# A change to a kernel

A Trainium2 kernel in raw Bass. Each change is traced through the code before it is run; then its result is given, and at the end why.

## The inputs

From the reference program:

~~~python
D_MODEL = 1024
BATCH = 1
SEQ = 256
DEPTH = 1
D_MIX = D_MODEL
D_S5 = D_MIX // 2
S5_GROUP = 16
N_S5_GROUPS = D_S5 // S5_GROUP
S5_STATE = 64
D_GDN = D_MIX - D_S5
GDN_HEAD_DIM = 128
N_GDN_HEADS = D_GDN // GDN_HEAD_DIM
CONV_WIDTH = 4
CHUNK = 64
D_IN = D_S5 + 4 * D_GDN + 2 * N_GDN_HEADS
N_EXPERT_GROUPS = 4
EXPERTS_PER_GROUP = 8
N_EXPERTS = N_EXPERT_GROUPS * EXPERTS_PER_GROUP
TOP_K_IN_GROUP = 2
D_EXPERT = D_MODEL // 4
N_MOD = 6
EPS = 1e-6
DEPTH_2 = 4
N_MIXERS = 3
N_A = (DEPTH_2 + 2) // 3
N_B = (DEPTH_2 + 1) // 3
N_C = DEPTH_2 // 3
D_FF = 2816
NEG_INF = -1e30
HEADS_A = 16
HEAD_DIM_A = D_MODEL // HEADS_A
LEFT_CHUNKS = 8
BAND = (LEFT_CHUNKS + 1) * CHUNK
REL_CLIP = 128
GMLP_CHUNK = 128
D_GATE = D_MODEL
GMLP_GROUPS = 8
GMLP_GROUP_DIM = D_GATE // GMLP_GROUPS
HEADS_C = 8
HEAD_DIM_C = D_MODEL // (2 * HEADS_C)
Q_BLOCK = 128
_drawn_inputs = setup_inputs
def setup_inputs(seed=0):
    out = dict(first_inputs(seed))
    for name, value in second_inputs(seed + 1).items():
        if name != "x":
            out[name + "_2"] = value
    return out
def setup_inputs(seed=0):
    import zlib
    import numpy as np
    out = dict(_drawn_inputs(seed))
    spreads = {}
    factors = {'norm1_g': 3.311,
     'lam_re': 64.0,
     's5_b_re': 4.045,
     's5_b_im': 2.887,
     's5_c_re': 3.217,
     's5_c_im': 3.653,
     'b_glu': 41.285,
     'gdn_norm_g': 3.7,
     'b_ln_g_2': 3.595,
     'b_ln_b_2': 3.162,
     'c_lambda_2': 2.888,
     'norm2_g': 5.974}
    for name, (base, spread) in spreads.items():
        noise = np.random.default_rng([zlib.crc32(name.encode()), seed]).standard_normal(out[name].shape)
        drawn = base * np.exp(spread * noise) if base else spread * noise
        out[name] = jnp.asarray(drawn.astype(out[name].dtype))
    for name, factor in factors.items():
        out[name] = (out[name] * factor).astype(out[name].dtype)
    return out
~~~

## The kernel

This version passes the check below. Parts that the changes do not touch are left out, as marked.

~~~python
import math
from contextlib import ExitStack
import numpy as np
import concourse.bass as bass
from concourse import mybir
F32 = mybir.dt.float32
F32R = mybir.dt.float32r
ALU = mybir.AluOpType
ACT = mybir.ActivationFunctionType
AX = mybir.AxisListType.X
P = 128
D = 1024
T = 256
KD = D // P
NT = T // P
EPS = 1e-6
N_EXPERTS = 32
N_GROUPS = 4
# ... lines 19 to 22 left out
LAYERS = 4
KINDS = [i % 3 for i in range(LAYERS)]
D_S5 = 512
CS5 = D_S5 // P
HEADS = 4
DK = 128
TH = HEADS * NT
# ... lines 30 to 35 left out
def _cols(spec):
# ... lines 37 to 39 left out
        at += n
# ... lines 41 to 47 stand in the diff
    i, j = np.arange(P)[:, None], np.arange(P)[None, :]
    mats = [i == j, i <= j, np.ones((P, P), bool), i + j == P - 1]
# ... lines 50 to 62 left out
class Plan:
# ... lines 64 to 66 left out
    def add(self, name, *counts):
# ... lines 68 to 79 left out
def build(nc, a, out):
    ctx = ExitStack()
    sems = {}
    def S(name):
        if name not in sems:
            sems[name] = ctx.enter_context(nc.semaphore(name))
        return sems[name]
    def sb(name, shape, dt=F32):
        return ctx.enter_context(nc.sbuf_tensor(name, shape, dt))
    with ctx:
# ... lines 90 to 95 left out
        act_lo = sb("act_lo", [P, KD, T], F32R)
# ... lines 97 to 100 left out
        scratch = sb("scratch", [P, 4096])
        junk = scratch[:, 0:1024]
        rows = scratch[:, 1024:3072].rearrange("p (s n) -> p s n", s=2)
# ... lines 104 to 111 left out
        diag = sb("diag", [P, NT, P])
        arena = sb("arena", [P, 16384])
        psum = ctx.enter_context(nc.psum_tensor("psum", [P, 8, 512], F32))
        acc = psum[:, 0:4, :]
        gu = psum[:, 4:8, :]
        def mat(name):
            return mats[:, MATS[name], :]
        def col(name, k=0, n=1):
            at = COLS[name][0] + k
            return cols[:, at:at + n]
        def area(block, n, blocks=1):
            return arena[:, 1024 * block:1024 * block + n]
        ident = mat("ident")
# ... lines 125 to 131 left out
        def load(sp, s, n, src):
            if not (isinstance(n, int) and n == 0):
                sp.wait_ge(lo_ready[s], n)
            k = src.shape[1]
            sp.dma_start(raw[s][:, :k * src.shape[2]].rearrange("p (k n) -> p k n", k=k), src).then_inc(raw_loaded[s], 16)
# ... lines 137 to 150 left out
        def proj_t(pe, s, bank, act_k=KD, m0=0, ms=2, k_cols=256, act_all=None):
            hi, lo = slab_views(s, 2048 // k_cols)
            for m in range(ms):
                for k in range(act_k):
                    if act_all and m == 0 and k == 4:
                        pe.wait_ge(S("act_lo"), act_all)
                    c = (m0 + m) * P
# ... lines 158 to 167 stand in the diff
                    last.then_inc(first_done, 1)
            return last
        ss_pre, ss_post = small[:, 0:2 * NT], small[:, 16:16 + 2 * NT]
        r_pre, r_post = small[:, 8:8 + NT], small[:, 24:24 + NT]
        HALF = D // 2
        def pre_act(act, n):
            for t in range(NT):
                for h in range(2):
                    if n == 0:
                        act.wait_ge(S("x_loaded"), 16)
# ... lines 178 to 189 left out
                    elif n > 2:
                        act.wait_ge(S("post_sums"), 2 * NT * (n - 2))
                    act.activation(junk[:, h * HALF:(h + 1) * HALF], x[:, t, h * HALF:(h + 1) * HALF], ACT.Square,
                                   scale=D ** -0.5, accum_out=ss_pre[:, 2 * t + h:2 * t + h + 1]).then_inc(S("pre_sums"), 1)
# ... lines 194 to 199 left out
        def rstd(pool, out_ap, in_ap, scale, eps, sem):
            power(pool, out_ap, pool.tensor_scalar(out_ap, in_ap, scale, eps, ALU.mult, ALU.add), sem)
        def rstd_of_halves(pool, out_ap, means, eps, sem):
            power(pool, out_ap, pool.tensor_scalar(out_ap, means[:, 0:1], means[:, 1:2], eps, ALU.add, ALU.add), sem)
        def pre_pool(pool, n):
# ... lines 205 to 228 stand in the diff
                for q, (t, b) in enumerate(quarters):
                    dve.wait_ge(S("transposed"), 2 * NT * n + q + 1)
                    for c in range(4):
                        k = 4 * b + c
                        last = dve.tensor_scalar(act_f[:, k, t * P:(t + 1) * P], gu[:, q, c * P:(c + 1) * P], scales(k), shifts(k),
                                                 ALU.mult, ALU.add)
                    last.then_inc(S("act_f"), 2)
            for q, (t, b) in enumerate(quarters):
                dve.wait_ge(S("act_hi"), 4 * n_act + q + 1)
                if shifts:
                    dve.tensor_tensor(act_quarter(act_lo, t, b), act_quarter(act_f, t, b), act_quarter(act_hi, t, b).bitcast(F32),
                                      ALU.subtract).then_inc(S("act_lo"), 1)
                else:
# ... lines 242 to 245 left out
                    last.then_inc(S("act_lo"), 1)
        def pre_hi_act(act, n, n_act, scales=None, n_f=None):
# ... lines 248 to 259 left out
        def split_dve(dve, n_act):
            for q in range(4):
                dve.wait_ge(S("act_hi"), 4 * n_act + q + 1)
                dve.tensor_tensor(act_lo[:, 2 * q:2 * q + 2, :], act_f[:, 2 * q:2 * q + 2, :],
                                  act_hi[:, 2 * q:2 * q + 2, :].bitcast(F32), ALU.subtract).then_inc(S("act_lo"), 1)
        def split_act(act, n_act, n_f):
            for q in range(4):
                act.wait_ge(S("act_f"), 8 * n_f + 2 * q + 2)
                act.activation(act_hi[:, 2 * q:2 * q + 2, :], act_f[:, 2 * q:2 * q + 2, :], ACT.Copy)\
# ... lines 269 to 274 stand in the diff
                ins.then_inc(S(name), 1)
                count[0] += 1
                eng.wait_ge(S(name), count[0])
# ... lines 278 to 280 left out
        def th_view(ap):
            return ap.rearrange("p (e n) -> p e n", n=P)
        def rep(ap, m):
            return ap.unsqueeze(1).to_broadcast([P, m, ap.shape[1]])
        def y_before(n):
            return 8 * (n // 3) + (0, 3, 5)[n % 3]
        def y_wait(eng, n, t, h):
            l, part = divmod(n, 3)
            if part == 1:
                if t:
                    eng.wait_ge(slab_used[1], PLAN.base[f"wo{l}"][1] + h + 1)
                else:
                    eng.wait_ge(S("y_ready"), y_before(n) + h + 1)
            elif t and h:
                eng.wait_ge(slab_used[GD], PLAN.base[f"ff{l}{'ab'[part // 2]}"][GD] + FF_STEPS)
            else:
                eng.wait_ge(S("y_ready"), y_before(n) + 2 * t + h + 1)
        def post_act(act, n, f):
            for t in range(NT):
                for h in range(2):
# ... lines 301 to 303 left out
                    if t:
                        act.wait_ge(S("post_sums"), 2 * NT * n + h + 1)
                    else:
                        act.wait_ge(S("pre_sums"), 2 * NT * (n + 3))
                    act.activation(junk[:, h * HALF:(h + 1) * HALF], acc[:, 2 * t + h, :], ACT.Square, scale=D ** -0.5 / f,
                                   accum_out=ss_post[:, 2 * t + h:2 * t + h + 1]).then_inc(S("post_sums"), 1)
        def post_pool(pool, n, f):
            for t in range(NT):
                pool.wait_ge(S("post_sums"), 2 * NT * n + 2 * t + 2)
                if n:
                    pool.wait_ge(S("x_half"), 2 * NT * (n - 1) + 2 * t + 2)
# ... lines 315 to 327 stand in the diff
                    dve.scalar_tensor_tensor(x[:, t, hs], xn(t)[:, hs], r_post[:, t:t + 1], x[:, t, hs], ALU.mult, ALU.add)\
# ... lines 329 to 418 left out
        def ff_down(pe, b, hb, i, first, last, n_post=None):
# ... lines 420 to 436 left out
        def ff_pe(pe, name, n, hb, n_act, n_post=None, gate=None):
# ... lines 438 to 448 left out
        def head_act(act, name, *which):
            for j in which or range(2):
                if name:
                    split_hi(act, *slab_at(name, j))
        def head_dve(dve, name, *which):
            for j in which or range(2):
                if name:
                    split_lo(dve, *slab_at(name, j))
# ... lines 457 to 459 left out
        def next_lo(dve, name, j, n):
            if j + 2 < n:
                split_lo(dve, *slab_at(name, j + 2))
# ... lines 463 to 468 left out
        def cols_pe(pe, name, n0, n1, kind, evac0, act0=None):
            def one(i, s, act_all=None):
                pe.wait_ge(lo_ready[s], i + (PLAN.base[name][s] + 1))
                pe.wait_ge(S("proj_evac"), i * 2 + (evac0 + s - 1))
# ... lines 473 to 478 left out
            if act0 is not None:
                pe.wait_ge(S("act_lo"), act0 + 3)
                one(first, 0, act0 + 4)
                one(first, 1)
                first += 1
            with pe.Fori(first, n1 // 2) as i:
# ... lines 485 to 495 stand in the diff
            for j in range(4):
                next_hi(act, name, j, 4)
            head_act(act, nxt, 0)
# ... lines 499 to 503 left out
        def tiny(n):
            at[0] += n
            return small[:, at[0] - n:at[0]]
        eps_col, one_col, warm = tiny(1), tiny(1), tiny(1)
# ... lines 508 to 515 left out
        N_ADA, ADA_FIRST = 6 * D // 256, 2 * D // 256
# ... lines 517 to 549 left out
            sem = S("proj_evac" if j < ADA_FIRST else "ada_evac")
# ... lines 551 to 561 left out
                done(dve.tensor_tensor(modc[:, q, :], modc[:, q, :], col("b_ada", q * KD, KD), ALU.add))
# ... lines 563 to 578 left out
        def s5_param_dve(dve, done):
# ... lines 580 to 593 left out
            dve.tensor_scalar(k_s, k_s, -1.0, math.pi / 2, ALU.mult, ALU.add).then_inc(S("s5_angle"), 1)
# ... lines 595 to 612 left out
        def s5_tables_pool(pool, done):
# ... lines 614 to 617 left out
            pool.memset(e_im[:, :, 0:1], 0.0)
# ... lines 619 to 624 stand in the diff
                    m2 = arena[:, 15360:15360 + 16 * n].rearrange("p (j t) -> p j t", j=16)
                    src, dst = slice(at0, at0 + n), slice(d + at0, d + at0 + n)
                    pool.tensor_tensor(m1, e_re[:, :, src], bc(wr, n), ALU.mult)
                    done(pool.tensor_tensor(m2, e_im[:, :, src], bc(wi, n), ALU.mult))
                    done(pool.tensor_tensor(e_re[:, :, dst], m1, m2, ALU.subtract))
# ... lines 630 to 664 left out
        def w_in_act(act):
            for j in range(10):
                s = j % 2
                cols_used(act, "w_in", j)
                bank = psum[:, 4 + s, :].rearrange("p (m t) -> p m t", m=2)
# ... lines 670 to 793 left out
        def column_sums(pe, out_ap, sq_ap, sem):
            n = sq_ap.shape[1] // P
            for e in range(n):
                last = pe.matmul(out_ap[:, e:e + 1], sq_ap[:, e * P:(e + 1) * P], mat("ones")[:, 0:1], start=True, stop=True)
            last.then_inc(sem, 1)
        def diagonals(dve, out_ap, cols_ap, sem):
            n = cols_ap.shape[1] // 2
            for i in range(2):
                dve.tensor_tensor(th_view(out_ap[:, i * n * P:(i + 1) * n * P]), rep(ident, n), bc(cols_ap[:, i * n:(i + 1) * n], P),
                                  ALU.mult).then_inc(sem, 1)
        def rows_of(pe, bank, diag_ap, diag_sem, before, sem):
            n = diag_ap.shape[1] // 512
            for i in range(n):
                if i % (n // 2) == 0:
                    pe.wait_ge(diag_sem, before + 1 + i // (n // 2))
                last = pe.matmul(psum[:, bank + i, :], mat("ones"), diag_ap[:, i * 512:(i + 1) * 512], start=True, stop=True)
            last.then_inc(sem, 1)
        def blk(b):
            return area(b, 1024)
        def tok_view(ap):
            return ap.rearrange("p (c t) -> p c t", t=T)
        sq, qk_diag = arena[:, 6 * 1024:8 * 1024], arena[:, 8 * 1024:10 * 1024]
        qk_r, o_r = tiny(16), tiny(8)
# ... lines 817 to 826 left out
        o_f, o_sq, o_diag = blk(12), blk(13), blk(6)
        def banks(b, n=2):
            return psum[:, b:b + n, :].rearrange("p b n -> p (b n)")
        def gdn_pe(pe):
# ... lines 831 to 837 stand in the diff
            for e in range(TH):
# ... lines 839 to 845 stand in the diff
            last.then_inc(S("beta_rows"), 1)
            ada_pe(pe, ADA_FIRST + 12)
            pe.wait_ge(S("kb"), 1)
            pe.wait_ge(S("diff"), 1)
            kn, qn, kb = (tok_view(b) for b in (blk(4), blk(3), kb_t))
# ... lines 851 to 906 left out
            for h in range(HEADS):
                o0, o1 = banks(2)[:, 2 * h * P:(2 * h + 1) * P], banks(2)[:, (2 * h + 1) * P:(2 * h + 2) * P]
                pe.matmul(o0, vn03[:, h, :], qk3[:, 2 * h, :], start=True, stop=True)
                pe.matmul(o1, s13[:, h, :], qd3[:, h, :], start=True, stop=False)
# ... lines 911 to 918 stand in the diff
                act.activation(qkv[i], qkv[i], ACT.Silu).then_inc(S("qkv"), 1)
            for i in range(2):
                act.wait_ge(S("qkv"), i + 1)
                act.activation(sq[:, i * 1024:(i + 1) * 1024], blk(3 + i), ACT.Square).then_inc(S("qk_sq"), 1)
            act.wait_ge(S("gate_in"), 1)
            act.activation(e_s, e_s, ACT.Exp, scale=-1.0).then_inc(S("gate_exp"), 1)
            act.activation(bg_s, bg_s, ACT.Exp, scale=-1.0).then_inc(S("gate_exp"), 1)
# ... lines 926 to 933 stand in the diff
# ... lines 934 to 940 left out
            act.activation(nkc, psum[:, 0, :], ACT.Copy, scale=-1.0).then_inc(S("kc_read"), 1)
# ... lines 942 to 947 left out
# ... lines 948 to 955 stand in the diff
            heads_v = [ap.rearrange("p (h t) -> p h t", h=HEADS) for ap in (g_s, bg_s)]
            done(dve.tensor_tensor(heads_v[0], a_v[:, 0:4, :], col("dt_bias", 0, TH).rearrange("p (h t) -> p h t", h=HEADS), ALU.add))
# ... lines 958 to 965 left out
            done(dve.tensor_tensor(sp_s, sp_s, e_s, ALU.add))
            done(dve.scalar_tensor_tensor(g_s, sp_s, -1.0, ea_s, ALU.mult, ALU.mult))
            dve.tensor_copy(th_view(g_b), bc(g_s, P)).then_inc(S("g_rows"), 1)
            dve.tensor_copy(th_view(beta_b), bc(beta_s, P)).then_inc(S("g_rows"), 1)
            ada_dve(dve, done, ADA_FIRST + 10)
# ... lines 971 to 980 stand in the diff
            dve.wait_ge(S("qk_normed"), 2)
            dve.tensor_tensor(kb_t, blk(4), banks(0), ALU.mult).then_inc(S("kb"), 1)
            ada_dve(dve, done, ADA_FIRST + 12)
# ... lines 984 to 993 left out
            done(dve.tensor_tensor(th_view(diff), th_view(diff), rep(mat("upto"), TH), ALU.mult))
            dve.wait_ge(S("kk_qk"), 1)
            dve.tensor_tensor(n_t, banks(2), diff, ALU.mult).then_inc(S("n_qk"), 1)
            dve.wait_ge(S("kk_qk"), 2)
            dve.tensor_tensor(qk_t, banks(4), diff, ALU.mult).then_inc(S("n_qk"), 1)
# ... lines 999 to 1008 left out
            dve.tensor_tensor(th_view(vb), th_view(banks(2)), bc(beta_s, P), ALU.mult).then_inc(S("nat_read"), 1)
            dve.tensor_copy(th_view(m_inv), rep(ident, TH))
            dve.tensor_copy(th_view(mt_inv), rep(ident, TH)).then_inc(S("inv_start"), 1)
# ... lines 1012 to 1014 left out
            for lv in range(LEVELS):
                for hf in range(2):
                    dve.wait_ge(S("inv_p"), 2 * lv + hf + 1)
                    dve.tensor_tensor(th_view(halves[hf][2]), th_view(psum[:, hf, :]), rep(mat(f"level{lv}"), 4), ALU.mult)\
                       .then_inc(S("inv_masked"), 1)
                for hf in range(2):
                    dve.wait_ge(S("inv_q"), 2 * lv + hf + 1)
                    dve.tensor_tensor(halves[hf][0], halves[hf][0], psum[:, 2 + hf, :], ALU.subtract)
# ... lines 1023 to 1033 stand in the diff
                   .then_inc(S("act_f"), 1)
# ... lines 1035 to 1055 left out
        def router_dve(dve, done):
# ... lines 1057 to 1088 left out
            for t in range(NT):
                dst = comb[:, t, :].rearrange("p (g e) -> p g e", g=N_GROUPS)
# ... lines 1091 to 1126 left out
        o2, sub_diag = arena[:, 14336:16384], arena[:, 0:2048]
        sub_r = tiny(16)
        def same_before(l):
            return KINDS[:l].count(KINDS[l])
        def n_proj(l):
            return 8 if KINDS[l] == 1 else 12
# ... lines 1133 to 1153 left out
        def cols_dve(dve, l):
            name = f"mix{l}"
            for j in range(n_proj(l)):
                next_lo(dve, name, j, n_proj(l))
            head_dve(dve, f"wo{l}")
# ... lines 1159 to 1177 left out
        def att_pe(pe, l):
# ... lines 1179 to 1181 left out
            def scores(g):
# ... lines 1183 to 1191 left out
                for hh in range(2):
                    h = 2 * g + hh
                    rs, c, bank = slice((h % 2) * 64, (h % 2 + 1) * 64), h // 2, 2 * (g % 2) + hh
                    bias = bias_a[(4 * n + g // 2) % 2][:, 2 * (g % 2) + hh, :]
# ... lines 1196 to 1209 left out
            def out_of(g):
# ... lines 1211 to 1216 left out
                for hh in range(2):
                    p0, p1 = pt_a[:, hh * SC:hh * SC + T], pt_a[:, hh * SC + T:(hh + 1) * SC]
                    if KINDS[l] == 0:
                        h = 2 * g + hh
                        dst, vs = psum[hh * 64:(hh + 1) * 64, 6 + g % 2, 0:T], slice(h * 64, (h + 1) * 64)
                    else:
                        dst, vs = psum[:, 6 + g % 2, 0:T], slice(g * P, (g + 1) * P)
# ... lines 1224 to 1227 left out
            if KINDS[l] == 2:
                pe.wait_ge(S("lam_prod"), 1)
                pe.matmul(psum[:, 7, 0:2], mat("ones"), lam_p, start=True, stop=True).then_inc(S("lam_sum"), 1)
# ... lines 1231 to 1233 left out
            for g in range(TURNS):
                if g + 2 < TURNS:
                    scores(g + 2)
                if g:
                    out_of(g - 1)
                turned(g)
            out_of(TURNS - 1)
# ... lines 1241 to 1248 stand in the diff
                act.wait_ge(S("lam_sum"), 1)
                act.activation(lam_e, psum[:, 7, 0:2], ACT.Exp).then_inc(S("lam_exp"), 1)
            def exps(g):
# ... lines 1252 to 1255 left out
                for i, ks in enumerate((slice(0, T), slice(T, SC))):
                    for hh in range(2):
                        e = 2 * i + hh
                        act.activation(prob_a[gt % 2][:, hh, ks], psum[:, 2 * (g % 2) + hh, ks], ACT.Exp, bias=mx_a[gt % 2][:, e:e + 1],
                                       accum_out=sum_a[gt % 2][:, e:e + 1]).then_inc(S("exp"), 1)
            def read_out(g):
# ... lines 1262 to 1265 left out
                else:
                    act.activation(act_f[:, g, :], o, ACT.Copy)
                    act.activation(o2[:, g * T:(g + 1) * T], o, ACT.Square).then_inc(S("att_read"), 1)
            exps(0)
            exps(1)
            for g in range(TURNS):
                act.wait_ge(S("pt_raw"), TURNS * n + g + 1)
                act.wait_ge(S("att_o"), TURNS * n + g)
                act.activation(pt_a, banks(4, 2)[:, 0:2 * SC], ACT.Copy).then_inc(S("pt"), 1)
                if g + 2 < TURNS:
                    exps(g + 2)
                if g:
# ... lines 1278 to 1285 stand in the diff
                lam = col("lam_c", 0, 4).rearrange("p (a b) -> p a b", b=2)
                dve.tensor_tensor(lam_p, lam[:, :, 0], lam[:, :, 1], ALU.mult).then_inc(S("lam_prod"), 1)
                done(dve.tensor_scalar(subg, col("subln"), 1.0 - LAMBDA_INIT, None, ALU.mult))
# ... lines 1289 to 1310 left out
            for g in range(TURNS):
                normalise(g)
# ... lines 1313 to 1382 stand in the diff
        def pre_cols(l, i):
            return lambda k: col("pre", (3 * l + i) * KD + k)
        def row_load(pool, r):
# ... lines 1386 to 1389 left out
            pool.dma_start(rows[:, r % 2, :], a["rows"][r:r + 1, :].to_broadcast([P, D])).then_inc(S(f"row_loaded{r % 2}"), 16)
# ... lines 1391 to 1396 stand in the diff
            sp.wait_ge(S("ada_used"), ADA_FIRST)
            load(sp, GD, PLAN.base["w_glu"][GD], a["w_glu"].rearrange("(k p) n -> p k n", p=P))
            w_out = lambda j: col_slab(a["w_out"], 256 * j)
            for j in range(ADA_FIRST, N_ADA):
                ada_load(sp, j)
            sp.wait_ge(S("ada_used"), N_ADA)
# ... lines 1403 to 1418 left out
            def layer_ff(l, half_ff):
                wi, wo = a[f"{half_ff}_w_in"], a[f"{half_ff}_w_out"]
# ... lines 1421 to 1434 left out
            for t in range(NT):
                sp.wait_ge(S("x_half"), 2 * NT * (3 * LAYERS - 1) + 2 * t + 2)
                sp.dma_start(out[t * P:(t + 1) * P, :], x[:, t, :]).then_inc(S("stored"), 16)
            sp.wait_ge(S("stored"), 32)
        @block.gpsimd
        def _(pool):
            done = steps(pool, "pool_order")
            pool.dma_start(wsmall[:, :, 0:36], a["w_router"].rearrange("(k p) n -> p k n", p=P)).then_inc(S("narrow_loaded"), 16)
# ... lines 1443 to 1449 stand in the diff
            row_load(pool, 1)
            final_pool(pool)
            pre_pool(pool, 2)
            for l in range(LAYERS):
# ... lines 1454 to 1466 left out
                if l < LAYERS - 1:
                    pre_pool(pool, 5 + 3 * l)
                    row_load(pool, 3 * l + 4)
        @block.scalar
# ... lines 1471 to 1477 stand in the diff
            s5_param_act(act)
# ... lines 1479 to 1516 left out
        def _(dve):
            done = steps(dve, "dve_order")
            dve.wait_ge(S("cols_loaded"), 16)
            dve.wait_ge(S("mats_loaded"), 16)
# ... lines 1521 to 1527 stand in the diff
            head_dve(dve, "w_in", 1)
            w_in_dve(dve, done)
            s5_dve(dve, done)
            gdn_dve(dve, done)
# ... lines 1532 to 1538 stand in the diff
            router_dve(dve, done)
            ff_dve(dve, "moe", N_EXPERTS, 0, "ff0a", gate_bank)
# ... lines 1541 to 1551 stand in the diff
                else:
                    cols_dve(dve, l)
                    att_dve(dve, l, done)
# ... lines 1555 to 1561 stand in the diff
                post_dve(dve, 3 * l + 2, 3 * l + 3)
        @block.tensor
        def _(pe):
# ... lines 1565 to 1576 left out
            for l in range(LAYERS):
                pre_pe(pe, 2 + 3 * l)
                ff_pe(pe, f"ff{l}a", FF_STEPS, ff_hb(l, 0), act_index(l, 0), 3 * l)
                pre_pe(pe, 3 + 3 * l)
                nt = 4 if KINDS[l] == 1 else 8
                cols_pe(pe, f"mix{l}", 0, nt, "t", proj_base(l), 4 * act_index(l, 1))
                cols_pe(pe, f"mix{l}", nt, nt + 4, "n", proj_base(l))
                if KINDS[l] == 1:
                    gmlp_pe(pe)
                else:
                    att_pe(pe, l)
                wo_pe(pe, f"wo{l}", act_index(l, 2), post=True)
                pre_pe(pe, 4 + 3 * l)
                ff_pe(pe, f"ff{l}b", FF_STEPS, ff_hb(l, 1), act_index(l, 3), 3 * l + 2)
def kernel(**inputs):
# ... lines 1592 to 1594 left out
    def chunks(row):
        return row.reshape(-1, P).T
# ... lines 1597 to 1615 left out
    parts = {
        "lam_re": states(v["lam_re"][0]), "lam_im": states(v["lam_im"][0]),
        "log_step": states(np.repeat(v["log_step"][0][:, None], 64, 1)),
        "s5_d": chunks(v["s5_d"][0]), "b_glu": chunks(v["b_glu"][0]),
        "conv_w": v["conv_w"][0].reshape(CONV, 12, P).transpose(2, 1, 0).reshape(P, -1),
        "norm1": chunks(v["norm1_g"][0]), "norm2": chunks(v["norm2_g"][0]), "pre": pre,
# ... lines 1622 to 1627 stand in the diff
    cols = np.zeros((P, NCOLS), np.float32)
# ... lines 1629 to 1631 left out
    rows = np.concatenate([v["normf_g"][None], v["norm_g_2"][:, [1, 3, 5], :].reshape(-1, D)], 0)
    arrays = {
        "x": v["x"][0], "w_ada": v["w_ada"][0], "b_ada": v["b_ada"], "w_in": v["w_in"][0], "w_glu": v["w_glu"][0],
        "w_out": v["w_out"][0], "w_router": np.concatenate([v["w_router_grp"][0], v["w_router_exp"][0]], 1),
# ... lines 1636 to 1642 stand in the diff
    }
# ... lines 1644 to 1653 left out
~~~

## The check

Each version is built for the chip and then run in the instruction-level simulator with its race detector on. The run must end, and the outputs must be finite and agree with the reference within bounds. A version can fail by a data race, a semaphore race, a deadlock, NaN or inf, wrong values, a read of memory that it has not written, or a refusal by the build. The simulator fills memory that was never written with NaN and refuses most reads of bytes that still belong to an earlier tile.

## Change 1, to the kernel above

~~~diff
--- before.py
+++ after.py
@@ -41,7 +41,7 @@
     return at
 NCOLS = _cols([("lam_re", 16), ("lam_im", 16), ("log_step", 16), ("s5_d", CS5), ("b_glu", CS5),
                ("conv_w", 12 * CONV), ("norm1", KD), ("norm2", KD), ("pre", LAYERS * 3 * KD), ("gdn_g", 1),
-               ("subln", 1), ("c", KD), ("dt_bias", TH), ("a_log", TH), ("lam_c", 4), ("b_ada", 4 * KD),
+               ("subln", 1), ("c", KD), ("dt_bias", TH), ("a_log", TH), ("lam_c", 4), ("b_ada", 4 * KD), ("ln_g", KD), ("ln_b", KD),
                ("c_re", S5_TILES * 32), ("c_im", S5_TILES * 32)])
 MATS = {name: i for i, name in enumerate(["ident", "upto", "ones", "flip"] + [f"level{k}" for k in range(LEVELS)])}
 def constants():
@@ -158,10 +158,12 @@
                     last = three(pe, psum[:, bank, m * T:(m + 1) * T], (hi[:, k, c:c + P], lo[:, k, c:c + P]),
                                  (act_hi[:, k, :], act_lo[:, k, :]), k == 0, k == act_k - 1)
             return last
-        def proj_n(pe, s, out_of, first_done=None):
+        def proj_n(pe, s, out_of, first_done=None, act0=None):
             hi, lo = slab_views(s, KD)
             for t in range(NT):
                 for k in range(KD):
+                    if act0 is not None and t == 0 and k % 2 == 0:
+                        pe.wait_ge(S("act_lo"), act0 + k // 2 + 1)
                     last = three(pe, out_of(t), (act_hi[:, k, t * P:(t + 1) * P], act_lo[:, k, t * P:(t + 1) * P]),
                                  (hi[:, k, :], lo[:, k, :]), k == 0, k == KD - 1)
                 if first_done and t == 0:
@@ -205,24 +207,24 @@
             for t in range(NT):
                 pool.wait_ge(S("pre_sums"), 2 * NT * n + 2 * t + 2)
                 if n:
-                    pool.wait_ge(S("diag"), NT * (n - 1) + t + 1)
+                    pool.wait_ge(S("normed"), 2 * NT * (n - 1) + 2 * t + 2)
                 rstd_of_halves(pool, r_pre[:, t:t + 1], ss_pre[:, 2 * t:2 * t + 2], EPS, S("pre_rstd"))
         def pre_pe(pe, n):
             for t in range(NT):
-                pe.wait_ge(S("diag"), NT * n + t + 1)
-                for k in range(KD):
-                    last = pe.matmul(gu[:, 2 * t + k // 4, (k % 4) * P:(k % 4 + 1) * P], x[:, t, k * P:(k + 1) * P], diag[:, t, :],
-                                     start=True, stop=True)
-                    if k % 4 == 3:
-                        last.then_inc(S("transposed"), 1)
+                for b in range(2):
+                    pe.wait_ge(S("normed"), 2 * NT * n + 2 * t + b + 1)
+                    for c in range(4):
+                        k = 4 * b + c
+                        last = pe.transpose(gu[:, 2 * t + b, c * P:(c + 1) * P], normed_rows(n, t)[:, k * P:(k + 1) * P], ident)
+                    last.then_inc(S("transposed"), 1)
         def act_quarter(ap, t, b):
             return ap[:, 4 * b:4 * b + 4, t * P:(t + 1) * P]
-        def pre_diag_dve(dve, n):
+        def pre_rows_dve(dve, n):
             for t in range(NT):
                 dve.wait_ge(S("pre_rstd"), NT * n + t + 1)
-                if n:
-                    dve.wait_ge(S("transposed"), 2 * NT * n)
-                dve.tensor_scalar(diag[:, t, :], ident, r_pre[:, t:t + 1], None, ALU.mult).then_inc(S("diag"), 1)
+                for h in range(2):
+                    hs = slice(h * HALF, (h + 1) * HALF)
+                    dve.tensor_scalar(normed_rows(n, t)[:, hs], x[:, t, hs], r_pre[:, t:t + 1], None, ALU.mult).then_inc(S("normed"), 1)
         def pre_dve(dve, n, n_act, scales, shifts=None):
             quarters = [(t, b) for t in range(NT) for b in range(2)]
             if shifts:
@@ -269,6 +271,8 @@
                    .then_inc(S("act_hi"), 1)
         def xn(t):
             return arena[:, 14336 + t * D:14336 + (t + 1) * D]
+        def normed_rows(n, t):
+            return xn(t) if n else scratch[:, (1 + t) * D:(2 + t) * D]
         def steps(eng, name):
             count = [0]
             def done(ins):
@@ -315,13 +319,14 @@
                 rstd_of_halves(pool, r_post[:, t:t + 1], ss_post[:, 2 * t:2 * t + 2], EPS / (f * f), S("post_rstd"))
         def post_dve(dve, n, row):
             dve.wait_ge(S(f"row_loaded{row % 2}"), 16 * (row // 2 + 1))
-            g = rows[:, row % 2, :].rearrange("p (b n) -> p b n", b=2)
-            for t in range(NT):
-                dve.wait_ge(S("post_sums"), 2 * NT * n + 2 * t + 2)
+            for t in range(NT):
                 if n:
                     dve.wait_ge(S("x_half"), 2 * NT * n)
-                dve.tensor_tensor(xn(t).rearrange("p (b n) -> p b n", b=2), acc[:, 2 * t:2 * t + 2, :], g, ALU.mult).then_inc(S("y_gained"), 1)
-                dve.wait_ge(S("y_gained"), NT * n + t + 1)
+                for h in range(2):
+                    dve.wait_ge(S("post_sums"), 2 * NT * n + 2 * t + h + 1)
+                    hs = slice(h * HALF, (h + 1) * HALF)
+                    dve.tensor_tensor(xn(t)[:, hs], acc[:, 2 * t + h, :], rows[:, row % 2, hs], ALU.mult).then_inc(S("y_gained"), 1)
+                dve.wait_ge(S("y_gained"), 2 * NT * n + 2 * t + 2)
                 dve.wait_ge(S("post_rstd"), NT * n + t + 1)
                 for h in range(2):
                     hs = slice(h * HALF, (h + 1) * HALF)
@@ -485,11 +490,11 @@
                 one(i, 0)
                 one(i, 1)
         def wo_pe(pe, name, n_act, post=False):
-            pe.wait_ge(S("act_lo"), 4 * n_act + 4)
             for j in range(4):
                 s, n = slab_at(name, j)
                 pe.wait_ge(lo_ready[s], n + 1)
-                proj_n(pe, s, lambda t: acc[:, 2 * t + j // 2, (j % 2) * T:(j % 2 + 1) * T], S("y_ready") if post and j % 2 else None)\
+                proj_n(pe, s, lambda t: acc[:, 2 * t + j // 2, (j % 2) * T:(j % 2 + 1) * T], S("y_ready") if post and j % 2 else None,
+                       None if j else 4 * n_act)\
                     .then_inc(slab_used[s], 1)
         def wo_act(act, name, nxt):
             act.activation(warm, warm, ACT.Silu)
@@ -619,6 +624,8 @@
             pool.tensor_copy(wr, cos_s)
             done(pool.tensor_copy(wi, sin_s))
             for d in (1, 2, 4, 8, 16, 32, 64, 128):
+                if d == 64:
+                    pre_pool(pool, 0)
                 for at0 in range(0, d, 64):
                     n = min(d, 64)
                     m1 = arena[:, 14336:14336 + 16 * n].rearrange("p (j t) -> p j t", j=16)
@@ -831,7 +838,7 @@
             upto = mat("upto")
             pe.wait_ge(S("qk_sq"), 2)
             pe.wait_ge(S("glu_gate"), CS5)
-            column_sums(pe, psum[:, 0, 0:16], sq, S("qk_sums"))
+            column_sums(pe, psum[:, 0, 0:16], sq, S("head_sums"))
             ada_pe(pe, ADA_FIRST + 10)
             pe.wait_ge(S("g_rows"), 2)
             pe.matmul(psum[:, 7, 32:32 + TH], upto, g_s, start=True, stop=True).then_inc(S("g_cum"), 1)
@@ -839,7 +846,7 @@
                 last = pe.matmul(banks(4)[:, e * P:(e + 1) * P], th_view(g_b)[:, e, :], upto, start=True, stop=True)
             last.then_inc(S("g_cum_rows"), 1)
             ada_pe(pe, ADA_FIRST + 11)
-            rows_of(pe, 0, qk_diag, S("qk_diag"), 0, S("qk_rows"))
+            rows_of(pe, 0, qk_diag, S("head_diag"), 0, S("head_rows"))
             pe.wait_ge(S("qk_normed"), 2)
             for e in range(TH):
                 last = pe.matmul(banks(0)[:, e * P:(e + 1) * P], th_view(beta_b)[:, e, :], ident, start=True, stop=True)
@@ -911,8 +918,8 @@
                 last = pe.matmul(o1, vn13[:, h, :], qk3[:, 2 * h + 1, :], start=False, stop=True)
             last.then_inc(S("gdn_o"), 1)
             pe.wait_ge(S("gdn_sq"), 1)
-            column_sums(pe, psum[:, 4, 0:TH], o_sq, S("gdn_sums"))
-            rows_of(pe, 0, o_diag, S("gdn_diag"), 0, S("gdn_rows"))
+            column_sums(pe, psum[:, 4, 0:TH], o_sq, S("head_sums"))
+            rows_of(pe, 0, o_diag, S("head_diag"), 2, S("head_rows"))
         def gdn_act(act):
             for i in range(3):
                 act.wait_ge(S("convolved"), 2 * i + 2)
@@ -926,8 +933,8 @@
             act.activation(ea_s, col("a_log", 0, TH), ACT.Exp).then_inc(S("gate_exp"), 1)
             act.wait_ge(S("gate_exp"), 1)
             act.activation(e_s, e_s, ACT.Ln, bias=one_col).then_inc(S("gate_ln"), 1)
-            act.wait_ge(S("qk_sums"), 1)
-            act.activation(qk_r, psum[:, 0, 0:16], ACT.Sqrt, bias=eps_col).then_inc(S("qk_root"), 1)
+            act.wait_ge(S("head_sums"), 1)
+            act.activation(qk_r, psum[:, 0, 0:16], ACT.Sqrt, bias=eps_col).then_inc(S("head_root"), 1)
             act.wait_ge(S("g_cum_rows"), 1)
             act.activation(eg, banks(4), ACT.Exp).then_inc(S("eg"), 1)
             act.wait_ge(S("gc"), 1)
@@ -948,8 +955,8 @@
             act.wait_ge(S("gdn_o"), 1)
             act.activation(o_sq, banks(2), ACT.Square).then_inc(S("gdn_sq"), 1)
             act.activation(o_f, banks(2), ACT.Copy).then_inc(S("gdn_of"), 1)
-            act.wait_ge(S("gdn_sums"), 1)
-            act.activation(o_r, psum[:, 4, 0:TH], ACT.Sqrt, bias=eps_col, scale=1.0 / DK).then_inc(S("gdn_root"), 1)
+            act.wait_ge(S("head_sums"), 2)
+            act.activation(o_r, psum[:, 4, 0:TH], ACT.Sqrt, bias=eps_col, scale=1.0 / DK).then_inc(S("head_root"), 1)
         def gdn_dve(dve, done):
             dve.wait_ge(S("gates_raw"), 1)
             a_v = psum[:, 7, 0:16].rearrange("p (t e) -> p e t", t=NT)
@@ -971,10 +978,10 @@
             dve.wait_ge(S("g_cum"), 1)
             dve.tensor_copy(gc_s, psum[:, 7, 32:32 + TH]).then_inc(S("gc"), 1)
             ada_dve(dve, done, ADA_FIRST + 11)
-            dve.wait_ge(S("qk_root"), 1)
+            dve.wait_ge(S("head_root"), 1)
             done(dve.reciprocal(qk_r, qk_r))
-            diagonals(dve, qk_diag, qk_r, S("qk_diag"))
-            dve.wait_ge(S("qk_rows"), 1)
+            diagonals(dve, qk_diag, qk_r, S("head_diag"))
+            dve.wait_ge(S("head_rows"), 1)
             dve.scalar_tensor_tensor(blk(3), blk(3), DK ** -0.5, banks(0), ALU.mult, ALU.mult).then_inc(S("qk_normed"), 1)
             dve.tensor_tensor(blk(4), blk(4), banks(2), ALU.mult).then_inc(S("qk_normed"), 1)
             dve.wait_ge(S("beta_rows"), 1)
@@ -1023,11 +1030,11 @@
                     dve.tensor_tensor(halves[hf][1], halves[hf][1], psum[:, 4 + hf, :], ALU.subtract).then_inc(S("inv_done"), 1)
             head_dve(dve, "w_out")
             mod_dve(dve, done, 2, "norm2")
-            dve.wait_ge(S("gdn_root"), 1)
+            dve.wait_ge(S("head_root"), 2)
             done(dve.reciprocal(o_r, o_r))
-            diagonals(dve, o_diag, o_r, S("gdn_diag"))
+            diagonals(dve, o_diag, o_r, S("head_diag"))
             dve.wait_ge(S("gdn_of"), 1)
-            dve.wait_ge(S("gdn_rows"), 1)
+            dve.wait_ge(S("head_rows"), 2)
             done(dve.tensor_tensor(o_f, o_f, banks(0), ALU.mult))
             for h in range(HEADS):
                 dve.scalar_tensor_tensor(act_f[:, CS5 + h, :], tok_view(o_f)[:, h, :], col("gdn_g"), zs[:, h, :], ALU.mult, ALU.mult)\
@@ -1241,8 +1248,8 @@
             if KINDS[l] == 2:
                 pe.wait_ge(S("att_read"), TURNS * (same_before(l) + 1))
                 pe.wait_ge(S("exp"), 4 * TURNS * (n + 1))
-                column_sums(pe, psum[:, 0, 0:16], o2, S("sub_sums"))
-                rows_of(pe, 0, sub_diag, S("sub_diag"), 2 * same_before(l), S("sub_rows"))
+                column_sums(pe, psum[:, 0, 0:16], o2, S("head_sums"))
+                rows_of(pe, 0, sub_diag, S("head_diag"), 4 + 2 * same_before(l), S("head_rows"))
         def att_act(act, l):
             n = ATT.index(l)
             if KINDS[l] == 2:
@@ -1278,8 +1285,8 @@
                     read_out(g - 1)
             read_out(TURNS - 1)
             if KINDS[l] == 2:
-                act.wait_ge(S("sub_sums"), same_before(l) + 1)
-                act.activation(sub_r, psum[:, 0, 0:16], ACT.Sqrt, bias=eps_col, scale=1.0 / P).then_inc(S("sub_root"), 1)
+                act.wait_ge(S("head_sums"), same_before(l) + 3)
+                act.activation(sub_r, psum[:, 0, 0:16], ACT.Sqrt, bias=eps_col, scale=1.0 / P).then_inc(S("head_root"), 1)
         def att_dve(dve, l, done):
             n = ATT.index(l)
             if KINDS[l] == 2:
@@ -1313,70 +1320,89 @@
                 if g + 2 < TURNS:
                     maxes(g + 2)
             if KINDS[l] == 2:
-                dve.wait_ge(S("sub_root"), same_before(l) + 1)
+                dve.wait_ge(S("head_root"), same_before(l) + 3)
                 done(dve.reciprocal(sub_r, sub_r))
-                diagonals(dve, sub_diag, sub_r, S("sub_diag"))
-                dve.wait_ge(S("sub_rows"), same_before(l) + 1)
+                diagonals(dve, sub_diag, sub_r, S("head_diag"))
+                dve.wait_ge(S("head_rows"), same_before(l) + 3)
                 for h in range(8):
                     dve.scalar_tensor_tensor(act_f[:, h, :], act_f[:, h, :], subg, psum[:, h // 2, (h % 2) * T:(h % 2 + 1) * T], ALU.mult, ALU.mult)\
                        .then_inc(S("act_f"), 1)
         GROUPS = 8
         u_b, v_b = tok_view(arena[:, 0:2048]), arena[:, 2048:4096].rearrange("p (t n) -> p t n", t=NT)
         ws_t, ws_in = th_view(blk(4)), th_view(blk(5))
-        ln_g, ln_b, bs_b, vc_sq = blk(6), blk(7), blk(8), blk(9)
-        v_sum, v_var, v_rstd = tiny(NT), tiny(NT), tiny(NT)
+        w_sum, bs_b, vc_sq = blk(6), blk(8), blk(9)
+        v_part = tiny(NT * 4)
+        v_mean, v_var, v_rstd = tiny(NT), tiny(NT), tiny(NT)
         def gmlp_loads(pool):
             pool.dma_start(ws_in, a["b_w_s"].rearrange("g t s -> t g s")).then_inc(S("ws_in"), 16)
-            for name, dst in (("b_ln_g", ln_g), ("b_ln_b", ln_b), ("b_b_s", bs_b)):
-                pool.dma_start(dst, a[name].to_broadcast([P, D])).then_inc(S("b_rows"), 16)
+            pool.dma_start(bs_b, a["b_b_s"].to_broadcast([P, D])).then_inc(S("b_rows"), 16)
         def gmlp_pe(pe):
             pe.wait_ge(S("ws_in"), 16)
             for g in range(GROUPS):
                 last = pe.transpose(banks(0)[:, g * P:(g + 1) * P], ws_in[:, g, :], ident)
             last.then_inc(S("ws_turned"), 1)
             pe.wait_ge(S("ws_t"), 1)
-            pe.wait_ge(S("v_normed"), NT)
-            for g in range(GROUPS):
-                for t in range(NT):
-                    last = pe.matmul(psum[:, g // 2, (g % 2) * T + t * P:(g % 2) * T + (t + 1) * P],
-                                     v_b[:, t, g * P:(g + 1) * P], ws_t[:, g, :], start=True, stop=True)
-            last.then_inc(S("spatial"), 1)
+            for i in range(2):
+                last = pe.matmul(psum[:, 2 + i, :], mat("ones"), blk(4)[:, i * 512:(i + 1) * 512], start=True, stop=True)
+            last.then_inc(S("w_sums"), 1)
+            pe.wait_ge(S("w_part"), GROUPS)
+            for t in range(NT):
+                pe.wait_ge(S("v_normed"), t + 1)
+                for g in range(GROUPS):
+                    last = pe.matmul(psum[:, 2 * t + g // 4, (g % 4) * P:(g % 4 + 1) * P], v_b[:, t, g * P:(g + 1) * P], ws_t[:, g, :],
+                                     start=True, stop=True)
+                    if g % 4 == 3:
+                        last.then_inc(S("spatial"), 1)
         def gmlp_act(act, l):
             name = f"mix{l}"
             for j in range(8):
                 cols_used(act, name, j)
                 bank = psum[:, 4 + j % 2, :].rearrange("p (m t) -> p m t", m=2)
-                dst = u_b[:, 2 * j:2 * j + 2, :] if j < 4 else v_b[:, :, (j - 4) * 256:(j - 3) * 256]
-                act.activation(dst, bank, ACT.Gelu).then_inc(S("proj_evac"), 1)
+                if j < 4:
+                    act.activation(u_b[:, 2 * j:2 * j + 2, :], bank, ACT.Gelu).then_inc(S("proj_evac"), 1)
+                else:
+                    i = j - 4
+                    act.activation(v_b[:, 0, i * 256:(i + 1) * 256], bank[:, 0, :], ACT.Gelu, accum_out=v_part[:, i:i + 1])
+                    act.activation(v_b[:, 1, i * 256:(i + 1) * 256], bank[:, 1, :], ACT.Gelu, accum_out=v_part[:, 4 + i:5 + i])\
+                       .then_inc(S("proj_evac"), 1)
                 next_hi(act, name, j, 8)
-            head_act(act, f"wo{l}")
-            for t in range(NT):
-                act.wait_ge(S("v_centred"), t + 1)
+            for t in range(NT):
+                act.wait_ge(S("v_mean"), 1)
                 if t:
                     act.wait_ge(S("v_sq"), t)
-                act.activation(vc_sq, v_b[:, t, :], ACT.Square, accum_out=v_var[:, t:t + 1]).then_inc(S("v_sq"), 1)
+                act.activation(vc_sq, v_b[:, t, :], ACT.Square, bias=v_mean[:, t:t + 1], accum_out=v_var[:, t:t + 1]).then_inc(S("v_sq"), 1)
+            head_act(act, f"wo{l}")
         def gmlp_pool(pool):
             pool.wait_ge(S("v_sq"), NT)
             rstd(pool, v_rstd, v_var, 1.0 / D, EPS, S("v_rstd"))
         def gmlp_dve(dve, l, done):
-            cols_dve(dve, l)
-            dve.wait_ge(S("ws_turned"), 1)
-            dve.tensor_tensor(ws_t, th_view(banks(0)), rep(mat("upto"), GROUPS), ALU.mult).then_inc(S("ws_t"), 1)
+            name = f"mix{l}"
+            for j in range(n_proj(l)):
+                next_lo(dve, name, j, n_proj(l))
+                if j == 2:
+                    dve.wait_ge(S("ws_turned"), 1)
+                    dve.tensor_tensor(ws_t, th_view(banks(0)), rep(mat("upto"), GROUPS), ALU.mult).then_inc(S("ws_t"), 1)
+                if j == 4:
+                    dve.wait_ge(S("w_sums"), 1)
+                    dve.wait_ge(S("b_rows"), 16)
+                    for g in range(GROUPS):
+                        gs = slice(g * P, (g + 1) * P)
+                        dve.scalar_tensor_tensor(w_sum[:, gs], banks(2)[:, gs], col("ln_b", g), bs_b[:, gs], ALU.mult, ALU.add)\
+                           .then_inc(S("w_part"), 1)
             dve.wait_ge(S("proj_evac"), proj_base(l) + 8)
-            for t in range(NT):
-                done(dve.reduce_sum(v_sum[:, t:t + 1], v_b[:, t, :], AX))
-                done(dve.tensor_scalar(v_sum[:, t:t + 1], v_sum[:, t:t + 1], -1.0 / D, None, ALU.mult))
-                dve.tensor_scalar(v_b[:, t, :], v_b[:, t, :], v_sum[:, t:t + 1], None, ALU.add).then_inc(S("v_centred"), 1)
-            dve.wait_ge(S("b_rows"), 48)
+            done(dve.reduce_sum(v_mean, v_part.rearrange("p (t i) -> p t i", t=NT), AX))
+            dve.tensor_scalar(v_mean, v_mean, -1.0 / D, None, ALU.mult).then_inc(S("v_mean"), 1)
             dve.wait_ge(S("v_rstd"), 1)
             for t in range(NT):
-                done(dve.scalar_tensor_tensor(v_b[:, t, :], v_b[:, t, :], v_rstd[:, t:t + 1], ln_g, ALU.mult, ALU.mult))
-                dve.tensor_tensor(v_b[:, t, :], v_b[:, t, :], ln_b, ALU.add).then_inc(S("v_normed"), 1)
-            dve.wait_ge(S("spatial"), 1)
+                dve.tensor_scalar(v_b[:, t, :], v_b[:, t, :], v_mean[:, t:t + 1], v_rstd[:, t:t + 1], ALU.add, ALU.mult)\
+                   .then_inc(S("v_normed"), 1)
+            dve.wait_ge(S("w_part"), GROUPS)
+            head_dve(dve, f"wo{l}")
+            dve.wait_ge(S("spatial"), 2 * NT)
             for g in range(GROUPS):
-                sv = psum[:, g // 2, (g % 2) * T:(g % 2 + 1) * T].rearrange("p (t n) -> p t n", t=NT)
+                sv = psum[:, 0:4, (g % 4) * P:(g % 4 + 1) * P].rearrange("p (t b) n -> p t b n", t=NT)[:, :, g // 4, :]
                 y = act_f[:, g, :].rearrange("p (t n) -> p t n", t=NT)
-                done(dve.tensor_tensor(y, sv, rep(bs_b[:, g * P:(g + 1) * P], NT), ALU.add))
+                done(dve.scalar_tensor_tensor(y, sv, col("ln_g", g), rep(w_sum[:, g * P:(g + 1) * P], NT), ALU.mult, ALU.add))
                 dve.tensor_tensor(act_f[:, g, :], act_f[:, g, :], u_b[:, g, :], ALU.mult).then_inc(S("act_f"), 1)
         def ff_hb(l, which):
             return N_EXPERTS + (2 * l + which) * FF_STEPS
@@ -1391,6 +1417,8 @@
         @block.sync
         def _(sp):
             for j in range(ADA_FIRST):
+                if j == ADA_FIRST - 1:
+                    sp.dma_start(x[:], a["x"].rearrange("(t p) n -> p t n", p=P)).then_inc(S("x_loaded"), 16)
                 ada_load(sp, j)
             sp.wait_ge(S("ada_used"), 2)
             cols_load(sp, "w_in", lambda j: col_slab(a["w_in"], 256 * j), *range(10))
@@ -1443,7 +1471,6 @@
             pool.dma_start(wsmall[:, :, 36:44], a["w_in"][:, 2560:2568].rearrange("(k p) n -> p k n", p=P)).then_inc(S("narrow_loaded"), 16)
             pool.dma_start(first[:], a["first"]).then_inc(S("first_loaded"), 16)
             pool.wait_ge(S("half"), 1)
-            pre_pool(pool, 0)
             s5_tables_pool(pool, done)
             pre_pool(pool, 1)
             row_load(pool, 0)
@@ -1471,7 +1498,6 @@
         def _(act):
             act.dma_start(cols[:], a["cols"]).then_inc(S("cols_loaded"), 16)
             act.dma_start(mats[:].rearrange("p m n -> p (m n)"), a["mats"]).then_inc(S("mats_loaded"), 16)
-            act.dma_start(x[:], a["x"].rearrange("(t p) n -> p t n", p=P)).then_inc(S("x_loaded"), 16)
             for part in (2, 5):
                 gate = slice(part * D, (part + 1) * D)
                 act.dma_start(mod[:, gate], a["b_ada"][:, gate].to_broadcast([P, D])).then_inc(S("bias_loaded"), 16)
@@ -1521,7 +1547,7 @@
             s5_param_dve(dve, done)
             for j in range(ADA_FIRST):
                 ada_dve(dve, done, j)
-            pre_diag_dve(dve, 0)
+            pre_rows_dve(dve, 0)
             mod_dve(dve, done, 0, "norm1")
             head_dve(dve, "w_in", 0)
             pre_dve(dve, 0, 0, lambda k: modc[:, 1, k:k + 1], lambda k: modc[:, 0, k:k + 1])
@@ -1532,7 +1558,7 @@
             split_dve(dve, 1)
             wo_dve(dve, "w_out", "moe")
             residual_dve(dve, done, 1, PLAN.base["w_out"][1] + 2, 2, False)
-            pre_diag_dve(dve, 1)
+            pre_rows_dve(dve, 1)
             pre_dve(dve, 1, 2, lambda k: modc[:, 3, k:k + 1], lambda k: modc[:, 2, k:k + 1])
             dve.wait_ge(S("first_loaded"), 16)
             head_dve(dve, "moe", 1)
@@ -1541,11 +1567,11 @@
             residual_dve(dve, done, GD, PLAN.base["moe"][GD] + N_EXPERTS, 5, True)
             final_dve(dve)
             for l in range(LAYERS):
-                pre_diag_dve(dve, 2 + 3 * l)
+                pre_rows_dve(dve, 2 + 3 * l)
                 pre_dve(dve, 2 + 3 * l, act_index(l, 0), pre_cols(l, 0))
                 ff_dve(dve, f"ff{l}a", FF_STEPS, ff_hb(l, 0), f"mix{l}")
                 post_dve(dve, 3 * l, 3 * l + 1)
-                pre_diag_dve(dve, 3 + 3 * l)
+                pre_rows_dve(dve, 3 + 3 * l)
                 pre_dve(dve, 3 + 3 * l, act_index(l, 1), pre_cols(l, 1))
                 if KINDS[l] == 1:
                     gmlp_dve(dve, l, done)
@@ -1555,7 +1581,7 @@
                 split_dve(dve, act_index(l, 2))
                 wo_dve(dve, f"wo{l}", f"ff{l}b")
                 post_dve(dve, 3 * l + 1, 3 * l + 2)
-                pre_diag_dve(dve, 4 + 3 * l)
+                pre_rows_dve(dve, 4 + 3 * l)
                 pre_dve(dve, 4 + 3 * l, act_index(l, 3), pre_cols(l, 2))
                 head_dve(dve, f"ff{l}b", 1)
                 ff_dve(dve, f"ff{l}b", FF_STEPS, ff_hb(l, 1), f"ff{l + 1}a" if l < LAYERS - 1 else None)
@@ -1622,6 +1648,7 @@
         "gdn_g": chunks(v["gdn_norm_g"][0]), "subln": chunks(v["c_subln_g_2"][0]), "c": chunks(v["c"][0]),
         "dt_bias": over_all(np.repeat(v["dt_bias"][0], NT)), "a_log": over_all(np.repeat(v["a_log"][0], NT)),
         "b_ada": v["b_ada"].reshape(6, KD, P)[[0, 1, 3, 4]].transpose(2, 0, 1).reshape(P, -1),
+        "ln_g": chunks(v["b_ln_g_2"][0]), "ln_b": chunks(v["b_ln_b_2"][0]),
         "lam_c": np.concatenate([lam.T, np.zeros((P - lam.shape[1], 4), lam.dtype)], 0),
         "c_re": outputs_of_state(v["s5_c_re"][0]), "c_im": outputs_of_state(v["s5_c_im"][0]),
     }
@@ -1636,7 +1663,7 @@
         "w_gate": v["w_gate"][0], "w_up": v["w_up"][0], "w_down": v["w_down"][0],
         "ff1_w_in": v["ff1_w_in_2"], "ff1_w_out": v["ff1_w_out_2"], "ff2_w_in": v["ff2_w_in_2"], "ff2_w_out": v["ff2_w_out_2"],
         "a_w_qkv": v["a_w_qkv_2"], "a_w_o": v["a_w_o_2"], "b_w_in": v["b_w_in_2"], "b_w_o": v["b_w_o_2"],
-        "c_w_qkv": v["c_w_qkv_2"], "c_w_o": v["c_w_o_2"], "b_w_s": v["b_w_s_2"][0], "b_ln_g": v["b_ln_g_2"], "b_ln_b": v["b_ln_b_2"],
+        "c_w_qkv": v["c_w_qkv_2"], "c_w_o": v["c_w_o_2"], "b_w_s": v["b_w_s_2"][0],
         "b_b_s": v["b_b_s_2"].reshape(1, -1), "cols": cols, "rows": rows, "rel_rows": rel.reshape(-1, 512), "mats": mats,
         "alibi": alibi, "first": first,
         "s5_b": np.concatenate([inputs_of_state(v["s5_b_re"][0]), inputs_of_state(v["s5_b_im"][0])], 1),
~~~

### Trace

1. The hunks in order:
 - `_cols`: adds `ln_g` and `ln_b`, 8 columns each.
 - `proj_n`: gains `act0`, staged waits on `act_lo`.
 - `pre_pool`, `pre_pe`, `pre_rows_dve`: DVE normalises rows into `normed_rows`, PE transposes them into banks 4 to 7, and semaphore `normed` replaces `diag`.
 - `normed_rows`: `xn(t)`, or `scratch[:, 1024:3072]` for n = 0.
 - `post_dve`: works in halves, and `y_gained` counts 4 per n.
 - `wo_pe`: the leading `act_lo` wait becomes `act0` at j = 0.
 - `s5_tables_pool`: `pre_pool(pool, 0)` runs at d = 64.
 - GDN and attention: `qk_*`, `gdn_*`, `sub_*` semaphores merge into `head_sums`, `head_root`, `head_diag`, `head_rows`.
 - gMLP: `w_sum`, `v_part`, `v_mean` are new, `w_sums` and `w_part` are new semaphores, the spatial bank layout changes, and DVE work moves inside the projection loop.
 - sync and scalar: the load of `x` moves from ACT's queue to SP's.
 - host: `ln_g`, `ln_b` go into `cols`; two arrays go away.

2. `normed` counts. DVE adds 1 for each (t, h), 4 per n. PE waits `2 * NT * n + 2 * t + b + 1`: for n = 0 that is 1, 2, 3, 4; for n = 1, 5 to 8; for n = 13, 53 to 56. The half h covers columns 512h to 512h+511, which are exactly k = 4b to 4b+3 with b = h. Pool waits `2 * NT * (n - 1) + 2 * t + 2` before rewriting `r_pre[:, t]`, so both DVE readers of the previous value are done. The counts close.

3. Does `pre_rows_dve` overwrite `xn(t)` too early? Its `pre_rstd` wait follows `pre_sums`, which ACT raises only after reading the updated `x`, so the DVE update that read `xn(t)` has finished. The previous transposes precede a whole projection and its sums. For n = 0 the bytes are `rows`; `row_load(pool, 0)` comes after `pre_pool(pool, 1)`, which waits for sums of an `x` that depends on those transposes. Other users of `scratch` lie in lines left out. Nothing printed breaks here.

4. `post_dve`: after `post_sums` reaches 4n+2t+h+1, ACT has finished with bank 2t+h and DVE reads that bank, while ACT may be on the next one. PE has completed that bank, since ACT's own read waited for it. `y_gained` rises twice per t, and the wait is 4n+2t+2: 2 and 4 for n = 0. It closes.

5. `wo_pe`: at j = 0, t = 0 the waits are 4n+1, +2, +3, +4 at k = 0, 2, 4, 6. `split_dve` writes tiles 2q and 2q+1 per increment, so k = 2q is covered. Could PE overwrite banks 0 to 3 while DVE still reads them? `split_dve` stands after `att_dve`, `gmlp_dve` or `gdn_dve` on the DVE queue, which the Trainium skill describes as strict FIFO, and its first increment belongs to a later DVE instruction. It closes.

6. Merged `head_*`: sums are 1 for q and k, 2 for the GDN output, 3 for layer 2 with `same_before` 0. The diag bases are 0, 2, 4, with two increments each; `rows_of` waits base+1 and base+2. Root and rows waits are 1, 2, 3. Each stage depends on the one before it, so no wait can be met by a later stage's increment. It closes.

7. gMLP mathematics: `w_sum` = column sum of masked `ws_t` times `ln_b`, plus the bias; the output is `ln_g` times the spatial product plus `w_sum`. Partition p of group g is channel gP+p, matching `chunks`. The spatial bank is 2t+g//4 at column (g%4)P, and `sv` rearranges banks as (t b) and takes b = g//4. Consistent. `Square` with bias `v_mean`, holding the negated mean, gives the variance sum. Consistent.

8. gMLP order. The DVE lines are:
 `next_lo(dve, name, j, n_proj(l))`
 `if j == 2: dve.wait_ge(S("ws_turned"), 1)`.
 When does PE raise `ws_turned`? Only in `gmlp_pe`, at `last.then_inc(S("ws_turned"), 1)`. The PE block, untouched by the diff, runs `cols_pe(pe, f"mix{l}", 0, nt, "t", ...)`, then `cols_pe(pe, f"mix{l}", nt, nt + 4, "n", ...)`, and only then `gmlp_pe(pe)`. Here nt = 4, so PE must go through slabs 0 to 7 first.

9. What does PE need for those slabs? `one(i, s)` begins with `pe.wait_ge(lo_ready[s], i + (PLAN.base[name][s] + 1))`. The low parts come from `split_lo` on DVE: slabs 0 and 1 from the head, slab j+2 from `next_lo` at j. By hand for l = 1:
 - j = 0 splits slab 2, j = 1 splits slab 3, j = 2 splits slab 4.
 - Still in j = 2, DVE stops at `ws_turned >= 1`.
 - PE can do slabs 0 to 4. For i = 2, s = 1, slab 5, it waits `lo_ready[1] >= base + 3`.
 - `lo_ready[1]` has risen for slabs 1 and 3 only, so it is at base + 2.
 - Slab 5 is split by `next_lo` at j = 3, behind DVE's wait.

10. Can anything break the cycle? Does an earlier layer leave `ws_turned` at 1? `KINDS` is 0, 1, 2, 0, so `gmlp_pe` runs once, at l = 1, and no earlier increment exists. Can DVE pass the wait and issue j = 3? Its stream executes the wait in order, and the `next_lo` of j = 3 follows it. Can PE reach `gmlp_pe` first? `gmlp_pe` follows both `cols_pe` calls in its stream, and the wait inside the `Fori` holds the stream. ACT's `next_hi` cannot supply the low part. The cycle is closed: DVE waits for PE's transposes, PE waits for DVE's slab 5.

11. The second inserted wait, `w_sums` at j = 4, has the same shape: `w_sums` is also raised in `gmlp_pe`, while slabs 6 and 7 are split at j = 4 and j = 5. It would hold DVE again before slab 7. The old code had the whole `cols_dve(dve, l)` before the `ws_turned` wait, which kept all splits ahead of it.

12. The remaining moves: `x` on SP is issued before `ada_load(7)`; the waits inside `ada_load` are left out. `small` grows by 8 columns through `v_part`; its width is left out. Neither shows a fault in the printed lines.

13. Weighing: the counts, the mathematics and the bank layout hold where printed. The cycle in steps 8 to 10 does not depend on the schedule and is met in layer 1 on every run, with no output yet stored. The forecast is a hang, with DVE at `ws_turned` and PE at `lo_ready[1]`.

Verdict before the run: it deadlocks (chance of passing: 4 in 100).

### Result

The version deadlocked.

~~~text
DeadlockException: Deadlock detected!
simulate(): machine quiescent with 14 timeline(s) still parked — deadlock:
  Core 0: PE waits for DVE, DVE waits for PE.
  The program has branches, so an instruction said to be still to come may never run.
  Core 0: PE is stuck at I-9207 (RegisterAlu, just before kernel.py:148): lo_ready1 (Sem107) is 82 and must be >= 83. DVE I-4423 (TensorTensor, kernel.py:144) would add 1, but comes 1 instruction after I-4421, where DVE is stuck; 34 more instructions would add to it.
  Core 0: DVE is stuck at I-4421 (TensorTensor, kernel.py:1384): ws_turned (Sem243) is 0 and must be >= 1. PE I-9267 (Matmult, kernel.py:1342) would add 1, but comes 58 instructions after I-9207,
~~~

## Trying a fix

Steps 8 to 10 found this fault: PE is held at `lo_ready1`, 82 of 83, and DVE at `ws_turned`, 0 of 1. Step 11's `w_sums` wait is the same slip. A repair must put both waits behind slab 7's split at j = 5; j = 6 and j = 7 do so.

~~~diff
--- before.py
+++ after.py
@@ -1380,8 +1380,8 @@
             for j in range(n_proj(l)):
                 next_lo(dve, name, j, n_proj(l))
-                if j == 2:
+                if j == 6:
                     dve.wait_ge(S("ws_turned"), 1)
                     dve.tensor_tensor(ws_t, th_view(banks(0)), rep(mat("upto"), GROUPS), ALU.mult).then_inc(S("ws_t"), 1)
-                if j == 4:
+                if j == 7:
                     dve.wait_ge(S("w_sums"), 1)
                     dve.wait_ge(S("b_rows"), 16)
~~~

By j = 5 `next_lo` has split slab 7, so PE can finish both `cols_pe` calls and raise `ws_turned`; DVE then raises `ws_t`, PE `w_sums`, and DVE `w_part`. ACT needs `v_mean` only after its last evacuation, and both heads of `wo1` follow. The risk is what the hang hid: the new gMLP arithmetic, the delayed heads, and the merged `head_*` counts in layer 2. Those close by hand, so a pass is likely. Chance of passing: 87 in 100.

The patched version passed the check.

The run confirms the cure: both waits now follow every split of the loop, though the patched version was not run on a chip. It adds no other order but gives up the interleaving: mask and `w_sum` run with no split left. "A repair must put both waits behind slab 7's split" is too strong: the transposes need `ws_in` and no slab, so `gmlp_pe`'s first part could be issued earlier on PE. Neither of the two changed lines was tested alone.

## Why change 1 failed

The deciding rule is that each engine runs its own stream in order, so a wait inside a producer loop holds back all that the loop has still to produce. It comes from the code and the message. Before the change, the whole of `cols_dve(dve, l)` stood ahead of the wait. The Trainium skill's page on hangs names an unsatisfiable set of waits as a cause, so a chip would hang too (not run).

The trace in hindsight. The forecast was right, and steps 8 to 10 decided it; the message confirms both ends. Step 11's second cycle is real by the printed order: j = 4 splits slab 6, the `w_sums` wait follows, and slab 7 is split only at j = 5. The run stopped before it, and the patched version does not have it. Steps 3 and 12 left open points to lines not printed (other users of `scratch`, the waits of `ada_load`, the width of `small`); the pass closes the first two for the simulator only.

To carry over. When a wait is moved into a producer loop, check that the engine raising its semaphore can reach that increment using only what the loop has produced so far; here, count the slabs split before the wait against those PE consumes before its transposes.
